# Two-layer conditioned transformer with mixers and a product-key expert feed-forward

A Trainium2 kernel in raw Bass, and a series of changes to it. Each change is traced through the code, then its result is given.

Each pass of `Fori(0, DEPTH)` runs one layer over 384 tokens, and the printed parts are mostly its product-key expert feed-forward. The sync engine streams weights through the four slots of `wring`, the tensor engine transposes and multiplies, the scalar engine evacuates PSUM, makes the high halves and applies the gelu, and the vector engine makes the low halves and routes tokens to experts. Gates and activations go through `gate_dram` and `act_dram`, and come back in groups of four expert blocks for the output products, which are summed in `acc`. Buffers of successive phases share SBUF bytes from `arena` on. Order between engines comes from hand-placed semaphores, whose `Signal` counts may start with a credit for buffers that are free at the start.

## The inputs

The reference program's inputs, by name, type and shape:

~~~text
x_prompt: float32 [1, 128, 1024]
x_sample: float32 [1, 256, 1024]
c: float32 [1, 1024]
cache_k: float32 [1, 2, 8, 128, 64]
cache_v: float32 [1, 2, 8, 128, 64]
c_ctx: float32 [1024]
norm1_g: float32 [2, 1024]
norm2_g: float32 [2, 1024]
w_ada: float32 [2, 1024, 6144]
b_ada: float32 [2, 6144]
w_in: float32 [2, 1024, 2560]
conv_w: float32 [2, 3, 256]
pool_w: float32 [2, 4, 64, 64]
pool_scale: float32 [2, 256]
rpb: float32 [2, 8, 15, 31]
w_out: float32 [2, 1024, 1024]
peer_wq: float32 [2, 1024, 2048]
peer_subkeys: float32 [2, 8, 2, 128, 128]
peer_u: float32 [2, 16384, 1024]
peer_v: float32 [2, 16384, 1024]
final_g: float32 [1024]
~~~

## The kernel

This version passes the check below. Parts that the changes do not touch are left out, as marked.

~~~python
from contextlib import ExitStack
import numpy as np
import concourse.bass as bass
from concourse import mybir
F32 = mybir.dt.float32
F32R = mybir.dt.float32r
U32 = mybir.dt.uint32
BF16 = mybir.dt.bfloat16
ALU = mybir.AluOpType
ACT = mybir.ActivationFunctionType
AX = mybir.AxisListType
P = 128
D = 1024
KC = D // P
DEPTH = 2
TCTX, TLAT = 128, 256
T = TCTX + TLAT
TB = T // P
SEGS = ((0, TCTX), (TCTX, T))
EPS = 1e-6
WCOLS = 256
AW = D // 4
CW = D // 2
NH, HD = 8, 64
SCALE = HD ** -0.5
GRID = 64
ROWS = TLAT // GRID
NCOLS = 16
DR, DC = 15, 31
TPW = 2 * GRID - 1
KEYS = TLAT + 128
PAD = 8
PW = T + 4 * PAD
SEG_AT = (PAD, TCTX + 3 * PAD)
PH, TOPK, NK = 8, 16, 128
HP = 2 * PH
NB = NK
G = 4
NG = NB // G
NEG = -3.0e38
ROW_ADA, ROW_G1, ROW_G2, ROW_PS, ROW_CONV, ROW_FG, NROWS = 0, 48, 56, 64, 66, 72, 80
SH1, SC1, GT1, SH2, SC2, GT2 = (KC * i for i in range(6))
C_ID, C_ONE, C_IOTA, C_FLIP, C_MASK, C_RCNT = 0, 128, 256, 384, 512, 576
NCONST = C_RCNT + 2 * T
N_ADA, N_IN, N_OUT, N_WQ = 24, 10, 4, 8
# ... lines 46 to 48 left out
W_SK0 = W_WQ0 + N_WQ
W_PER = W_SK0 + 2
WR = 4
U_PER = NB // 2
V_PER = 2 * NG
assert W_PER % WR == 0 and U_PER % WR == 0 and V_PER % WR == 0
FILLS = (W_PER + U_PER + V_PER) // WR
TOPK_STEPS, GATE_STEPS = 16, 16
EXP_STEP = 11
ROUTE_STEPS = 15
BASE = 16512
class Signal:
    def __init__(self, nc, ctx, name, per, credit=0):
        self.sem = ctx.enter_context(nc.semaphore(name))
        self.per, self.credit = per, credit
    def at(self, l, k):
        return l * self.per + (self.credit + k)
class Chain:
    def __init__(self, eng, sig, base, per):
        self.eng, self.sem, self.base, self.per, self.n = eng, sig.sem, base, per, 0
    def then(self, ins, passed=None):
        self.n += 1
        ins.then_inc(self.sem, 1)
        self.eng.wait_ge(self.sem, self.base + self.n)
        if passed is not None:
            self.eng.sem_inc(passed.sem, 1)
    def close(self):
        assert self.n == self.per, (self.n, self.per)
def build(nc, x_prompt, x_sample, c, cache_k, cache_v, c_ctx, norm1_g, norm2_g, w_ada, b_ada, w_in, conv_w,
# ... lines 78 to 80 left out
    place = [BASE]
    def at(name, shape, dtype=F32, offset=None):
        size = (2 if dtype == BF16 else 4) * int(np.prod(shape[1:]))
        if offset is None:
            offset = place[0]
            place[0] += -(-size // 32) * 32
        assert offset + size <= nc.sbuf_usable_end, (name, offset + size)
        return nc.alloc_sbuf_tensor_at(name, list(shape), dtype, offset=offset)
# ... lines 89 to 120 left out
    prT = at("prT", [P, 2, 3, P])
    c_nat = at("c_nat", [16, P])
    mix_cst = at("mix_cst", [P, NCONST - C_FLIP])
    place[0] = arena
    h_hi = at("h_hi", [P, KC, T], F32R)
    h_lo = at("h_lo", [P, KC, T], F32R)
    u_hi = at("u_hi", [P, 2, KC, P], F32R)
    u_lo = at("u_lo", [P, 2, KC, P], F32R)
    act_h = at("act_h", [P, 2, T])
    s_sb = at("s_sb", [P, HP, NK])
    s_all = at("s_all", [P, TB - 1, HP, NK])
    top_s = at("top_s", [P, HP, TOPK])
    top_iu = at("top_iu", [P, HP, TOPK], U32)
    best = at("best", [P, PH, TOPK])
    best_iu = at("best_iu", [P, PH, TOPK], U32)
    part = at("part", [P, 2, PH, TOPK])
    picked = at("picked", [P, 3, PH * TOPK])
    gsum = at("gsum", [P, 2, PH])
    one_a = at("one_a", [P, 2, P, 4], BF16)
    one_e = at("one_e", [P, 2, P, 4], BF16)
    one_b = at("one_b", [P, 2, 3, P, 4], BF16)
    g_all = at("g_all", [P, NK, P])
    pq = at("pq", [P, HP, T], offset=place[0] - 4 * NK * P)
    skT = at("skT", [P, HP, NK], offset=place[0] - 4 * NK * P + 4 * HP * T)
    h_at = BASE + 4 * C_FLIP + 4 * KC * T
    left = at("left", [P, HP, NK], offset=h_at)
    pickT = at("pickT", [P, 5, P], BF16, offset=h_at + 4 * HP * NK)
    gres = at("gres", [P, 2, P], offset=h_at + 4 * HP * NK + 10 * P)
    top_i = at("top_i", [P, HP, TOPK], offset=h_at + 4 * HP * NK + 18 * P)
    place[0] = arena
    v_hi = at("v_hi", [P, 4, 512], F32R)
    v_lo = at("v_lo", [P, 4, 512], F32R)
    w_hi = at("w_hi", [P, 2 * G, T], F32R)
    w_lo = at("w_lo", [P, 2 * G, T], F32R)
    gate2 = at("gate2", [P, 2, G, T])
    act2 = at("act2", [P, 2, G, T])
    w32 = at("w32", [P, 2, T])
    acc = at("acc", [P, TB, D])
    y_nat = at("y_nat", [P, TB, D], offset=arena)
    ps = ctx.enter_context(nc.psum_tensor([P, 8, 512], F32))
    tab_dram = nc.dram_tensor("bias_scratch", (NH * DR, TPW), F32)
    gate_dram = nc.dram_tensor("gate_scratch", (NK, P, T), F32).ap()
    act_dram = nc.dram_tensor("act_scratch", (NB, P, T), F32).ap()
# ... lines 164 to 170 left out
    def S(name, per, credit=0):
        return Signal(nc, ctx, name, per, credit)
# ... lines 173 to 214 left out
    NU = 3 * NH
# ... lines 216 to 225 left out
    xo_evac = S("xo_evac", KC, credit=2)
    pq_mm = S("pq_mm", HP)
    pq_evac = S("pq_evac", HP, credit=2)
    sk_mm = S("sk_mm", 4)
    sk_evac = S("sk_evac", 4)
    sc_mm = S("sc_mm", 4 * TB)
    sc_evac = S("sc_evac", 4 * TB)
    s_next = S("s_next", TB, credit=1)
    route_ch = S("route_ch", ROUTE_STEPS * TB)
    s_free = S("s_free", TB)
    gexp_in = S("gexp_in", TB)
    gexp_rdy = S("gexp_rdy", TB)
    pk_rdy = S("pk_rdy", TB)
    pk_mm = S("pk_mm", TB)
    pk_evac = S("pk_evac", TB)
    NQ = T // 4
    pt_ch = S("pt_ch", 4 * TB)
    oe_ch = S("oe_ch", NQ)
    one_rdy = S("one_rdy", NQ)
    gq_mm = S("gq_mm", NQ, credit=2)
    gq_evac = S("gq_evac", NQ, credit=2)
    g_st = S("g_st", 16 * TB, credit=16)
    hh_rdy = S("hh_rdy", 1)
    hl_rdy = S("hl_rdy", 1)
    ut_mm = S("ut_mm", 2 * NB)
    uhi_rdy = S("uhi_rdy", 2 * NB)
    ulo_rdy = S("ulo_rdy", 2 * NB, credit=2)
    h_mm = S("h_mm", NB, credit=2)
    gelu_rdy = S("gelu_rdy", NB, credit=2)
    act_st = S("act_st", 16 * NB)
    act_free = S("act_free", NB, credit=2)
    ga_ld = [S(f"ga_ld{i}", 32 * (NG // 2)) for i in range(2)]
    w32_rdy = S("w32_rdy", NB)
    whi_rdy = S("whi_rdy", NB)
    wlo_rdy = S("wlo_rdy", NB)
    NV = 2 * NB
# ... lines 262 to 276 left out
    def seg_cols(v):
        return slice(SEGS[v][0], SEGS[v][1])
    def unit(n):
        head, b = divmod(n, 3)
        return head, b, (3 if b else 1), slice(b * P, (b + 1) * P)
    def output_units(eng, unit_step):
        with eng.Fori(0, NG // 2 - 1) as i:
            for n in range(4 * G):
                unit_step(i, n, False)
        for n in range(4 * G):
            unit_step(NG // 2 - 1, n, True)
    @block.sync
    def _(sp):
# ... lines 290 to 295 left out
        with sp.Fori(0, DEPTH) as l:
# ... lines 297 to 305 left out
            for n in range(W_PER):
                for first, count, src in ((0, N_ADA, w_ada), (W_IN0, N_IN, w_in), (W_OUT0, N_OUT, w_out),
                                          (W_WQ0, N_WQ, peer_wq)):
                    if first <= n < first + count:
                        tile = src[l].rearrange("(k p) n -> p k n", p=P)[:, :, (n - first) * WCOLS:
                                                                         (n - first + 1) * WCOLS]
                        dst = wring[:, n % WR]
                if n >= W_SK0:
                    tile = peer_subkeys[l].rearrange("h q k d -> k (h q) d")[:, (n - W_SK0) * 8:
                                                                             (n - W_SK0 + 1) * 8]
                    dst = wring[:, n % WR].rearrange("p k n -> p (k n)")[:, 0:8 * P] \
                        .rearrange("p (s d) -> p s d", s=8)
                if n < WR:
                    sp.wait_ge(vlo_rdy.sem, vlo_rdy.at(l, G * (n + 1 - WR)))
                else:
                    sp.wait_ge(w_used.sem, w_used.at(l, n + 1 - WR))
                sp.dma_start(dst, tile).then_inc(w_ld[n % WR].sem, 16)
            def load_u(n, slot):
                sp.dma_start(wring[:, slot].rearrange("p k n -> p (k n)").rearrange("p (b d) -> p b d", b=2),
                             peer_u[l, bass.ds(n * (2 * P), 2 * P)].rearrange("(b p) d -> p b d", b=2)) \
                  .then_inc(w_ld[slot].sem, 16)
            def store_gates(tb):
                sp.wait_ge(gq_evac.sem, gq_evac.at(l, 0) + (tb + 1) * (NQ // TB))
                sp.dma_start(gate_dram[:, :, bass.ds(tb * P, P)].rearrange("a b t -> b a t"), g_all[:]) \
                  .then_inc(g_st.sem, 16)
            for n in range(WR):
                sp.wait_ge(w_used.sem, w_used.at(l, W_PER + n + 1 - WR))
                load_u(n, n)
            def more_u(i):
                for s in range(WR):
                    sp.wait_ge(ut_mm.sem, ut_mm.at(l, 0) + (i * (4 * WR) + 4 * (s + 1 - WR)))
                    load_u(i * WR + s, s)
            with sp.Fori(0, TB) as tb:
                for k in range(4):
                    more_u(tb * 4 + (k + 1))
                store_gates(tb)
            for k in range(3):
                more_u(4 * TB + 1 + k)
            def load_ga(g, buf):
                for dst, src in ((gate2, gate_dram), (act2, act_dram)):
                    sp.dma_start(dst[:, buf], src[bass.ds(g * G, G)].rearrange("b e t -> e b t")) \
                      .then_inc(ga_ld[buf].sem, 16)
            def load_v(g, half, slot):
                sp.dma_start(wring[:, slot].rearrange("p k n -> p (k n)").rearrange("p (b d) -> p b d", b=G),
                             peer_v[l, bass.ds(g * (G * P), G * P), half * 512:(half + 1) * 512]
                             .rearrange("(b p) d -> p b d", b=G)).then_inc(w_ld[slot].sem, 16)
            sp.wait_ge(g_st.sem, g_st.at(l, 16 * TB))
            sp.sem_inc(sp_passed.sem, 1)
            for n in range(WR):
                sp.wait_ge(ut_mm.sem, ut_mm.at(l, 2 * NB + 4 * (n + 1 - WR)))
                load_v(n // 2, n % 2, n)
            sp.wait_ge(act_st.sem, act_st.at(l, 16 * NB))
            sp.wait_ge(h_mm.sem, h_mm.at(l, NB))
            load_ga(0, 0)
            load_ga(1, 1)
            def group_loads(g, n, ga=True):
                if ga:
                    sp.wait_ge(w32_rdy.sem, l * NB + (g - 1) * G)
                    load_ga(g, n)
                for half in range(2):
                    slot = 2 * n + half
                    sp.wait_ge(vlo_rdy.sem, l * NV + (g * (2 * G) + (G * (half - 3) + vlo_rdy.credit)))
                    load_v(g, half, slot)
            with sp.Fori(1, NG // 2) as i:
                for n in range(2):
                    group_loads(i * 2 + n, n)
        for tb, dst in ((0, y_prompt[0]), (1, y_sample[0, 0:P]), (2, y_sample[0, P:2 * P])):
            sp.wait_ge(fo_evac.sem, 2 * (tb + 1))
            sp.dma_start(dst, y_nat[:, tb]).then_inc(y_st.sem, 16)
        sp.wait_ge(y_st.sem, 16 * TB)
    @block.gpsimd
    def _(pool):
        pool.sem_inc(act_free.sem, act_free.credit)
        nc.gpsimd.memset(pool_blk[:], 0.0).then_inc(zero_rdy.sem, 1)
        pool.wait_ge(zero_rdy.sem, 1)
        pool.sem_inc(pool_passed.sem, 1)
        with pool.Fori(0, DEPTH) as l:
            pool.wait_ge(xa_evac.sem, xa_evac.at(l, 0))
            pool.sem_inc(pool_passed.sem, 1)
            pool.wait_ge(xi_evac.sem, 2 * TB)
            pool.sem_inc(pool_passed.sem, 1)
            pool.dma_start(mix_cst[:], consts[:, C_FLIP:]).then_inc(mix_ld.sem, 16)
            nc.gpsimd.memset(bias_tab[:], 0.0)
            nc.gpsimd.memset(pool_in[:], 0.0).then_inc(pad_rdy.sem, 1)
            pool.wait_ge(pad_rdy.sem, pad_rdy.at(l, 1))
            pool.sem_inc(pool_passed.sem, 1)
            pool.dma_start(bias_tab[0:NH * DR, GRID - NCOLS:GRID - NCOLS + DC],
                           rpb[l].rearrange("h r c -> (h r) c")).then_inc(tab_ld.sem, 16)
            for g in range(4):
                half = slice((g % 2) * 64, (g % 2) * 64 + 64)
                pool.dma_start(pool_blk[half, g // 2, half], pool_w[l, g]).then_inc(poolw_ld.sem, 16)
            pool.dma_start(cK[:].rearrange("m (h d) -> m h d", h=NH), cache_k[0, l].rearrange("h m d -> m h d")) \
# ... lines 398 to 427 left out
            with pool.Fori(0, NB // 2) as i:
                for b in range(2):
                    pool.wait_ge(gelu_rdy.sem, l * NB + (i * 2 + (b + 1 + gelu_rdy.credit)))
                    pool.sem_inc(pool_passed.sem, 1)
                    pool.dma_start(act_dram[i * 2 + b], act_h[:, b]).then_inc(act_st.sem, 16)
                    pool.wait_ge(act_st.sem, (l * NB + (i * 2 + (b + 1))) * 16)
                    pool.sem_inc(act_free.sem, 1)
            pool.wait_ge(g_st.sem, g_st.at(l, 16 * TB))
            pool.sem_inc(pool_passed.sem, 1)
            nc.gpsimd.memset(acc[:], 0.0).then_inc(acc_zero.sem, 1)
    @block.tensor
    def _(pe):
        for sig in (vec_tr, gq_mm, h_mm, v_mm):
            pe.sem_inc(sig.sem, sig.credit)
        def sums(N):
            pe.wait_ge(sq_rdy.sem, N + 1)
            for k in range(KC):
                last = nc.tensor.matmul(ps[:, 5, 0:T], ones, h[:, k], start=(k == 0), stop=(k == KC - 1))
            last.then_inc(sum_mm.sem, 1)
# ... lines 447 to 455 left out
        with pe.Fori(0, DEPTH) as l:
# ... lines 457 to 461 left out
            def tile_in(n):
                pe.wait_ge(w_ld[n % WR].sem, w_ld[n % WR].at(l, 16 * (n // WR + 1)))
                return wring[:, n % WR]
            for n in range(N_ADA):
# ... lines 466 to 472 left out
            def column_blocks(tiles, first, mm, evac, src):
                for n in tiles:
                    w = tile_in(n)
                    for b in range(2):
                        m = 2 * (n - first) + b
                        pe.wait_ge(evac.sem, evac.at(l, m - 1))
                        for k in range(KC):
                            last = nc.tensor.matmul(ps[:, m % 2, 0:T], w[:, k, b * P:(b + 1) * P], src[:, k],
                                                    start=(k == 0), stop=(k == KC - 1))
                        last.then_inc(mm.sem, 1)
                    pe.wait_ge(mm.sem, mm.at(l, m + 1))
                    pe.sem_inc(w_used.sem, 1)
# ... lines 485 to 569 left out
            def route_scores(tb):
                for n in range(4):
                    if tb:
                        pe.wait_ge(sc_evac.sem, sc_evac.at(l, 4 * (tb - 1) + n + 1))
                    for k in range(4):
                        hp = 4 * n + k
                        last = nc.tensor.matmul(ps[:, n, k * P:(k + 1) * P], pq[:, hp, tb * P:(tb + 1) * P],
                                                skT[:, hp], start=True, stop=True)
                    last.then_inc(sc_mm.sem, 1)
            pe.wait_ge(pq_evac.sem, pq_evac.at(l, HP))
            pe.wait_ge(sk_evac.sem, sk_evac.at(l, 4))
            for tb in range(TB):
                route_scores(tb)
            def hidden_step(jb, s, transpose=True):
                J = l * NB + (jb * 8 + s)
                if transpose:
                    slot, b = ((s + 1) // 2) % WR, (s + 1) % 2
                    if b == 0:
                        pe.wait_ge(w_ld[slot].sem, (l * FILLS + (jb + (W_PER // WR + (s + 1) // 8 + 1))) * 16)
                    rows = wring[:, slot].rearrange("p k n -> p (k n)")
                    for hh in range(2):
                        pe.wait_ge(ulo_rdy.sem, 2 * J + (hh + 3))
                        for k in range(4):
                            at_ = b * D + (4 * hh + k) * P
                            last = nc.tensor.transpose(ps[:, 3 + hh, k * P:(k + 1) * P], rows[:, at_:at_ + P], ident)
                        last.then_inc(ut_mm.sem, 1)
                if s >= 0:
                    pe.wait_ge(ulo_rdy.sem, 2 * J + (2 + ulo_rdy.credit))
                    pe.wait_ge(gelu_rdy.sem, J + 1)
                    for k in range(KC):
                        for n, (u, hx) in enumerate(((u_hi, h_lo), (u_hi, h_hi), (u_lo, h_hi))):
                            last = nc.tensor.matmul(ps[:, 5 + s % 2, 0:T], u[:, s % 2, k], hx[:, k],
                                                    start=(k == 0 and n == 0), stop=(k == KC - 1 and n == 2))
                    last.then_inc(h_mm.sem, 1)
            pe.wait_ge(sc_evac.sem, sc_evac.at(l, 4 * TB))
            pe.wait_ge(hl_rdy.sem, hl_rdy.at(l, 1))
            hidden_step(0, -1)
            with pe.Fori(0, TB) as tb:
# ... lines 608 to 613 left out
                with pe.Fori(0, GATE_STEPS // 8) as i:
                    for s in range(8):
                        hidden_step(tb * 4 + (i + 2), s)
                        for a in range(2):
                            Q = (l * TB + tb) * (P // 4) + (i * 16 + (2 * s + a))
                            pe.wait_ge(one_rdy.sem, Q + 1)
                            pe.wait_ge(gq_evac.sem, Q + 1)
                            for k in range(4):
                                for n in range(3):
# ... lines 623 to 630 left out
            def unit_step(i, n, last_units):
                M = l * NV + (i * (4 * G) + n)
                group, half, b = n // (2 * G), (n // G) % 2, n % G
                bank = 3 * half
                pe.wait_ge(vlo_rdy.sem, M + (1 + vlo_rdy.credit))
                pe.wait_ge(wlo_rdy.sem, l * NB + (i * (2 * G) + (group * G + b + 1)))
                if b == 0:
                    pe.wait_ge(ac_evac.sem, l * (2 * NG) + (i * 4 + (2 * group + half + 1)))
                for tb in range(TB):
                    cols = slice(tb * P, (tb + 1) * P)
                    for k, (w, v) in enumerate(((w_hi, v_lo), (w_hi, v_hi), (w_lo, v_hi))):
                        last = nc.tensor.matmul(ps[:, bank + tb], w[:, group * G + b, cols], v[:, n % 4],
                                                start=(b == 0 and k == 0), stop=(b == G - 1 and k == 2))
                last.then_inc(v_mm.sem, 1)
            pe.wait_ge(gelu_rdy.sem, gelu_rdy.at(l, NB))
            pe.wait_ge(gq_evac.sem, gq_evac.at(l, NQ))
            pe.wait_ge(pk_evac.sem, pk_evac.at(l, TB))
            pe.sem_inc(pe_passed.sem, 1)
            output_units(pe, unit_step)
            for k in range(KC):
                pe.wait_ge(ac_evac.sem, ac_evac.at(l, 2 * NG))
                pe.wait_ge(xa_evac.sem, xa_evac.at(l, k - 1))
                for tb in range(TB):
                    last = nc.tensor.transpose(ps[:, k % 2, tb * P:(tb + 1) * P], acc[:, tb, k * P:(k + 1) * P],
# ... lines 655 to 666 left out
    def _(act):
# ... lines 668 to 694 left out
        with act.Fori(0, DEPTH) as l:
            act.wait_ge(vec_tr.sem, vec_tr.at(l, 1))
            nc.scalar.copy(vecs[:], ps[:, 7, 0:NROWS]).then_inc(vec_rdy.sem, 1)
            act.wait_ge(xi_evac.sem, 2 * TB)
            act.wait_ge(xa_evac.sem, xa_evac.at(l, 0))
# ... lines 700 to 719 left out
            act.wait_ge(kc_mm.sem, kc_mm.at(l, 1))
            nc.scalar.copy(k_out[:], ps[:, 5]).then_inc(kc_evac.sem, 1)
            act.wait_ge(ck_mm.sem, ck_mm.at(l, 1))
            nc.scalar.copy(cKT[:].rearrange("p k m -> p (k m)"), ps[:, 6]).then_inc(ck_evac.sem, 1)
            for n in range(NU + 2):
                if n < NU:
# ... lines 726 to 748 left out
            act.wait_ge(h_rdy.sem, h_rdy.at(l, 2))
            nc.scalar.copy(h_hi[:], h[:]).then_inc(hh_rdy.sem, 1)
            for m in range(HP):
                act.wait_ge(pq_mm.sem, pq_mm.at(l, m + 1))
                nc.scalar.copy(pq[:, m], ps[:, m % 2, 0:T]).then_inc(pq_evac.sem, 1)
            for n in range(4):
                act.wait_ge(sk_mm.sem, sk_mm.at(l, n + 1))
# ... lines 756 to 763 left out
            def hidden_step(jb, s, transpose=True, gelu=True):
                J = l * NB + (jb * 8 + s)
                if gelu:
                    p = (s - 1) % 2
                    act.wait_ge(h_mm.sem, J + h_mm.credit)
                    act.wait_ge(act_free.sem, J)
                    nc.scalar.activation(act_h[:, p], ps[:, 5 + p, 0:T], ACT.Gelu_apprx_tanh) \
                        .then_inc(gelu_rdy.sem, 1)
                if transpose:
                    for hh in range(2):
                        act.wait_ge(ut_mm.sem, 2 * J + (hh + 3))
                        act.wait_ge(h_mm.sem, J + h_mm.credit)
                        nc.scalar.copy(u_hi[:, (s + 1) % 2, 4 * hh:4 * hh + 4],
                                       ps[:, 3 + hh].rearrange("p (k e) -> p k e", e=P)).then_inc(uhi_rdy.sem, 1)
            hidden_step(0, -1, gelu=False)
            def last_gelu(jb):
                act.wait_ge(h_mm.sem, l * NB + (jb * 8 + h_mm.credit))
                act.wait_ge(act_free.sem, l * NB + jb * 8)
                nc.scalar.activation(act_h[:, 1], ps[:, 6, 0:T], ACT.Gelu_apprx_tanh).then_inc(gelu_rdy.sem, 1)
            with act.Fori(0, TB) as tb:
                for s in range(TOPK_STEPS):
                    hidden_step(tb * 4, s, gelu=s > 0)
                    if s == EXP_STEP:
                        act.wait_ge(gexp_in.sem, l * TB + tb + 1)
                        nc.scalar.activation(picked[:, 2], picked[:, 2], ACT.Exp).then_inc(gexp_rdy.sem, 1)
                act.wait_ge(pk_mm.sem, l * TB + tb + 1)
                nc.scalar.copy(pickT[:, 0:2], ps[:, 2, 0:2 * P].rearrange("p (k t) -> p k t", k=2))
                nc.scalar.copy(gres[:, 0], ps[:, 2, 2 * P:3 * P]).then_inc(pk_evac.sem, 1)
                act.wait_ge(s_free.sem, l * TB + tb + 1)
                nc.scalar.copy(s_sb[:], s_all[:, (tb + 1) // 2]).then_inc(s_next.sem, 1)
                act.wait_ge(g_st.sem, (l * TB + (tb + 1)) * 16)
                with act.Fori(0, GATE_STEPS // 8) as i:
                    for s in range(8):
                        hidden_step(tb * 4 + (i + 2), s)
                        for a in range(2):
                            Q = (l * TB + tb) * (P // 4) + (i * 16 + (2 * s + a))
                            act.wait_ge(gq_mm.sem, Q + (1 + gq_mm.credit))
                            nc.scalar.copy(g_all[:, :, bass.ds(i * 64 + (8 * s + 4 * a), 4)],
                                           ps[:, a].rearrange("p (t i) -> p i t", t=4)).then_inc(gq_evac.sem, 1)
                last_gelu(tb * 4 + 4)
            with act.Fori(4 * TB, NB // 8 - 1) as jb:
                for s in range(8):
                    hidden_step(jb, s, gelu=s > 0)
                last_gelu(jb + 1)
            for s in range(8):
                hidden_step(NB // 8 - 1, s, transpose=s < 7, gelu=s > 0)
            last_gelu(NB // 8)
            def v_hi_step(i, n, lap=0):
                M = l * NV + (i * (4 * G) + n)
                n = n % (4 * G)
                tile = n // G
                act.wait_ge(w_ld[tile].sem, (l * FILLS + (i + ((W_PER + U_PER) // WR + 1 + lap))) * 16)
                act.wait_ge(v_mm.sem, M + 1)
                nc.scalar.copy(v_hi[:, n % 4], wring[:, tile].rearrange("p k n -> p (k n)")
                               [:, (n % G) * 512:(n % G + 1) * 512]).then_inc(vhi_rdy.sem, 1)
            def w_hi_step(B, at_, p):
                act.wait_ge(w32_rdy.sem, l * NB + (B + 1))
                nc.scalar.copy(w_hi[:, at_], w32[:, p]).then_inc(whi_rdy.sem, 1)
            act.wait_ge(g_st.sem, g_st.at(l, 16 * TB))
            act.wait_ge(act_free.sem, act_free.at(l, NB))
            v_hi_step(0, 0)
            v_hi_step(0, 1)
            for b in range(G):
                w_hi_step(b, b, b % 2)
            def unit_step(i, n, last_units):
                if not (last_units and n >= 4 * G - 2):
                    v_hi_step(i, n + 2, (n + 2) // (4 * G))
                if n % 2 == 0 and not (last_units and n >= 2 * G):
                    b = n // 2 + G
                    w_hi_step(i * (2 * G) + b, b % (2 * G), b % 2)
            output_units(act, unit_step)
        act.wait_ge(xa_evac.sem, xa_evac.at(DEPTH, 0))
        norm(2 * DEPTH, None, None)
        for n in range(2 * TB):
            tb, half = divmod(n, 2)
            bank = (0, 1, 2, 3, 4, 6)[n]
            act.wait_ge(fo_mm.sem, n + 1)
            nc.scalar.copy(y_nat[:, tb, half * 512:(half + 1) * 512], ps[:, bank]).then_inc(fo_evac.sem, 1)
    @block.vector
    def _(dve):
        for sig in (xo_evac, ulo_rdy, vlo_rdy, ac_evac, xa_evac):
            dve.sem_inc(sig.sem, sig.credit)
        V = nc.vector
        def norm(N):
# ... lines 848 to 859 left out
        def add_gated(gate_row, bank, k, evac):
            for v in range(2):
                last = V.scalar_tensor_tensor(x[:, k, seg_cols(v)], ps[:, bank, seg_cols(v)],
                                              mods[:, gate_row + k, v:v + 1], x[:, k, seg_cols(v)],
                                              ALU.mult, ALU.add)
            last.then_inc(evac.sem, 1)
        dve.wait_ge(const_ld.sem, 48)
        V.tensor_copy(iota4[:], iota.unsqueeze(2).to_broadcast([P, P, 4])).then_inc(iota_rdy.sem, 1)
        with dve.Fori(0, DEPTH) as l:
            norm(2 * l)
# ... lines 870 to 883 left out
            def tap(w, b):
                return vecs[:, ROW_CONV + 2 * w + b:ROW_CONV + 2 * w + b + 1]
# ... lines 886 to 942 left out
            dve.wait_ge(hh_rdy.sem, hh_rdy.at(l, 1))
            V.tensor_tensor(h_lo[:], h[:], h_hi[:].bitcast(F32), ALU.subtract).then_inc(hl_rdy.sem, 1)
            def hidden_step(jb, s):
                J = l * NB + (jb * 8 + s)
                for hh in range(2):
                    dve.wait_ge(uhi_rdy.sem, 2 * J + (hh + 3))
                    part_ = slice(4 * hh, 4 * hh + 4)
                    V.tensor_tensor(u_lo[:, (s + 1) % 2, part_], ps[:, 3 + hh].rearrange("p (k e) -> p k e", e=P),
                                    u_hi[:, (s + 1) % 2, part_].bitcast(F32), ALU.subtract) \
                        .then_inc(ulo_rdy.sem, 1)
            hidden_step(0, -1)
            with dve.Fori(0, TB) as tb:
                B = l * TB + tb
                ch = Chain(dve, route_ch, B * ROUTE_STEPS, ROUTE_STEPS)
                dve.wait_ge(sc_evac.sem, sc_evac.at(l, 4))
                dve.wait_ge(s_next.sem, B + 1)
                dve.wait_ge(iota_rdy.sem, 1)
                dve.sem_inc(dve_passed.sem, 1)
                for n in range(HP):
                    last = V.max(top_s[:, n, 0:8], s_sb[:, n])
                ch.then(last)
                hidden_step(tb * 4, 0)
                for n in range(HP):
                    last = V.match_replace(left[:, n], top_s[:, n, 0:8], s_sb[:, n], NEG)
                ch.then(last)
                hidden_step(tb * 4, 1)
                for n in range(HP):
                    V.max_index(top_iu[:, n, 0:8], top_s[:, n, 0:8], s_sb[:, n])
                hidden_step(tb * 4, 2)
                for n in range(HP):
                    last = V.max(top_s[:, n, 8:16], left[:, n])
                ch.then(last)
                hidden_step(tb * 4, 3)
                for n in range(HP):
                    last = V.max_index(top_iu[:, n, 8:16], top_s[:, n, 8:16], left[:, n])
                ch.then(last)
                hidden_step(tb * 4, 4)
                tops = top_s[:].rearrange("p (h q) k -> p h q k", q=2)
                cand = s_sb[:].rearrange("p (h q) (a b) -> p h (q a) b", q=2, b=TOPK)
                ch.then(V.tensor_tensor(cand, tops[:, :, 0].unsqueeze(3).to_broadcast([P, PH, TOPK, TOPK]),
                                        tops[:, :, 1].unsqueeze(2).to_broadcast([P, PH, TOPK, TOPK]), ALU.add))
# ... lines 984 to 1037 left out
                V.reduce_sum(picked[:, 1], picks[1].rearrange("p h a b -> p (h a) b"), AX.X) \
                    .then_inc(pk_rdy.sem, 1)
                hidden_step(tb * 4, 14)
                hidden_step(tb * 4, 15)
                dve.wait_ge(pk_evac.sem, B + 1)
                ch = Chain(dve, pt_ch, B * 4, 4)
                ch.then(V.tensor_copy(pickT[:, 2], gres[:, 0]))
                ch.then(V.tensor_tensor(gres[:, 1], gres[:, 0], pickT[:, 2], ALU.subtract))
                ch.then(V.tensor_copy(pickT[:, 3], gres[:, 1]))
                ch.then(V.tensor_tensor(pickT[:, 4], gres[:, 1], pickT[:, 3], ALU.subtract), dve_passed)
                ch.close()
                with dve.Fori(0, GATE_STEPS // 8) as i:
                    for s in range(8):
                        for a in range(2):
                            Q = B * (P // 4) + (i * 16 + (2 * s + a))
                            tok = bass.ds(i * 64 + (8 * s + 4 * a), 4)
                            def per_token(row):
                                return pickT[:, row, tok].unsqueeze(1).to_broadcast([P, P, 4])
                            dve.wait_ge(gq_mm.sem, Q + 1)
                            V.tensor_tensor(one_e[:, a], iota4[:], per_token(0), ALU.is_equal) \
                                .then_inc(oe_ch.sem, 1)
                            V.tensor_tensor(one_a[:, a], iota4[:], per_token(1), ALU.is_equal)
                            dve.wait_ge(oe_ch.sem, Q + 1)
                            for k in range(3):
                                last = V.tensor_tensor(one_b[:, a, k], one_e[:, a], per_token(2 + k), ALU.mult)
                            last.then_inc(one_rdy.sem, 1)
                        hidden_step(tb * 4 + (i + 2), s)
            with dve.Fori(4 * TB, NB // 8 - 1) as jb:
                for s in range(8):
                    hidden_step(jb, s)
            for s in range(7):
                hidden_step(NB // 8 - 1, s)
            def v_lo_step(i, n):
                M = l * NV + (i * (4 * G) + n)
                n = n % (4 * G)
                dve.wait_ge(vhi_rdy.sem, M + 1)
                V.tensor_tensor(v_lo[:, n % 4], wring[:, n // G].rearrange("p k n -> p (k n)")
                                [:, (n % G) * 512:(n % G + 1) * 512], v_hi[:, n % 4].bitcast(F32),
                                ALU.subtract).then_inc(vlo_rdy.sem, 1)
            def w_mult(B, buf, b, p):
                V.tensor_tensor(w32[:, p], act2[:, buf, b], gate2[:, buf, b], ALU.mult).then_inc(w32_rdy.sem, 1)
            def w_lo_step(B, at_, p):
                dve.wait_ge(whi_rdy.sem, l * NB + (B + 1))
                V.tensor_tensor(w_lo[:, at_], w32[:, p], w_hi[:, at_].bitcast(F32), ALU.subtract) \
                    .then_inc(wlo_rdy.sem, 1)
            v_lo_step(0, 0)
            v_lo_step(0, 1)
            dve.wait_ge(ga_ld[0].sem, ga_ld[0].at(l, 32))
            for b in range(G):
                w_mult(b, 0, b, b % 2)
                w_lo_step(b, b, b % 2)
            dve.wait_ge(acc_zero.sem, acc_zero.at(l, 1))
            dve.sem_inc(dve_passed.sem, 1)
            def add_sums(i, e):
                half = e % 2
                dve.wait_ge(v_mm.sem, l * NV + (i * (4 * G) + (G * (e + 1) + v_mm.credit)))
                dve.wait_ge(ac_evac.sem, l * (2 * NG) + (i * 4 + (e + 1)))
                for tb in range(TB):
                    cols = slice(half * 512, (half + 1) * 512)
                    last = V.tensor_tensor(acc[:, tb, cols], acc[:, tb, cols], ps[:, 3 * half + tb], ALU.add)
                last.then_inc(ac_evac.sem, 1)
            def unit_step(i, n, last_units):
                next_w = n % 2 == 0 and not (last_units and n >= 2 * G)
                b = n // 2 + G
                B = i * (2 * G) + b
                if next_w:
                    buf = (b // G) % 2
                    if b % G == 0:
                        dve.wait_ge(ga_ld[buf].sem, (l * (NG // 2) + (i + (b // (2 * G) + 1))) * 32)
                    w_mult(B, buf, b % G, b % 2)
                if not (last_units and n >= 4 * G - 2):
                    v_lo_step(i, n + 2)
                if next_w:
                    w_lo_step(B, b % (2 * G), b % 2)
                if n % G == 1 and n >= G:
                    add_sums(i, n // G - 1)
                if n == 4 * G - 1:
                    add_sums(i, 3)
# ... lines 1116 to 1140 left out
INS = ["x_prompt", "x_sample", "c", "cache_k", "cache_v", "c_ctx", "norm1_g", "norm2_g", "w_ada", "b_ada",
       "w_in", "conv_w", "pool_w", "pool_scale", "rpb", "w_out", "peer_wq", "peer_subkeys", "peer_u",
       "peer_v", "final_g"]
OUTS = [(1, TCTX, D), (1, TLAT, D), (1, DEPTH, NH, TCTX, HD), (1, DEPTH, NH, TCTX, HD)]
def kernel(**inputs):
# ... lines 1146 to 1151 left out
    for name in INS + ["consts"]:
        a = _np.ascontiguousarray(constants() if name == "consts" else inputs[name])
        arrays[f"in_{name}_dram"] = a
        args.append(nc.dram_tensor(f"in_{name}_dram", a.shape, _mybir.dt.from_np(a.dtype), kind="ExternalInput").ap())
    for i, shape in enumerate(OUTS):
        args.append(nc.dram_tensor(f"out_{i}_dram", shape, F32, kind="ExternalOutput").ap())
# ... lines 1158 to 1161 left out
~~~

## The check

Each version is built for the chip and then run in the instruction-level simulator with its race detector on. The run must end, and the outputs must be finite and agree with the reference within bounds. A version can fail by a data race (a PSUM bank conflict among them), a semaphore race, a deadlock, NaN or inf, wrong values, a read of memory that it has not written, or a refusal by the build. The simulator fills memory that was never written with NaN and refuses most reads of bytes that still belong to an earlier tile.

## Change 1, to the kernel above

~~~diff
--- before.py
+++ after.py
@@ -127,8 +127,8 @@
     u_hi = at("u_hi", [P, 2, KC, P], F32R)
     u_lo = at("u_lo", [P, 2, KC, P], F32R)
     act_h = at("act_h", [P, 2, T])
-    s_sb = at("s_sb", [P, HP, NK])
-    s_all = at("s_all", [P, TB - 1, HP, NK])
+    s_all = at("s_all", [P, TB, HP, NK])
+    s_sb = at("s_sb", [P, HP, NK], offset=place[0] - 4 * HP * NK)
     top_s = at("top_s", [P, HP, TOPK])
     top_iu = at("top_iu", [P, HP, TOPK], U32)
     best = at("best", [P, PH, TOPK])
@@ -790,7 +790,7 @@
                 nc.scalar.copy(pickT[:, 0:2], ps[:, 2, 0:2 * P].rearrange("p (k t) -> p k t", k=2))
                 nc.scalar.copy(gres[:, 0], ps[:, 2, 2 * P:3 * P]).then_inc(pk_evac.sem, 1)
                 act.wait_ge(s_free.sem, l * TB + tb + 1)
-                nc.scalar.copy(s_sb[:], s_all[:, (tb + 1) // 2]).then_inc(s_next.sem, 1)
+                nc.scalar.copy(s_sb[:], s_all[:, tb]).then_inc(s_next.sem, 1)
                 act.wait_ge(g_st.sem, (l * TB + (tb + 1)) * 16)
                 with act.Fori(0, GATE_STEPS // 8) as i:
                     for s in range(8):
~~~

The change gives `s_all` a third slot, lays `s_sb` over that last slot, and makes the scalar engine refill `s_sb` from `s_all[:, tb]`. Two things are to be checked: whether each slot that the refill reads holds the scores the next block needs, and whether the copy at the last `tb`, where source and destination share bytes, is ordered against every other access to `s_sb`.

The refill's index runs 0, 1, 2 where `(tb + 1) // 2` ran 0, 1, 1. At `tb` 0 and 1 it therefore reads the same slots as the version it starts from, and token blocks 1 and 2 get their scores. With TB = 3 the refill at `tb` = 2 has no later block of the layer to serve. It reads slot 2, an index that `[P, TB - 1, HP, NK]` did not have, and the diff adds a reader for it but no writer.

`s_sb` takes 4 * 16 * 128 = 8192 bytes and is placed at `place[0] - 4 * HP * NK`, which is exactly slot 2. The wait on `s_free` and the increment of `s_next` around the copy are unchanged, so engine order is not what breaks. In every pass the vector engine writes all 2048 elements through `cand`, a view of `s_sb`, so the bytes belong to `s_sb`.

At `tb` = 2 the copy reads those bytes as `s_all[:, tb]`, and the simulator refuses the read. By address each value would only be copied onto itself.

Verdict: it reads memory that it has not written, or goes out of bounds.

Result: the version read memory that it had not written, or went out of bounds.

~~~text
RuntimeError: Attempt to read data for sbuf tensor s_all_88 (id: 45) accessed memory that's potentially conflicting with
  - s_sb_89 (line 88, 
~~~

## Change 2, to the kernel above

~~~diff
--- before.py
+++ after.py
@@ -956,7 +956,6 @@
                 ch = Chain(dve, route_ch, B * ROUTE_STEPS, ROUTE_STEPS)
                 dve.wait_ge(sc_evac.sem, sc_evac.at(l, 4))
                 dve.wait_ge(s_next.sem, B + 1)
-                dve.wait_ge(iota_rdy.sem, 1)
                 dve.sem_inc(dve_passed.sem, 1)
                 for n in range(HP):
                     last = V.max(top_s[:, n, 0:8], s_sb[:, n])
@@ -1044,7 +1043,7 @@
                 ch.then(V.tensor_copy(pickT[:, 2], gres[:, 0]))
                 ch.then(V.tensor_tensor(gres[:, 1], gres[:, 0], pickT[:, 2], ALU.subtract))
                 ch.then(V.tensor_copy(pickT[:, 3], gres[:, 1]))
-                ch.then(V.tensor_tensor(pickT[:, 4], gres[:, 1], pickT[:, 3], ALU.subtract), dve_passed)
+                ch.then(V.tensor_tensor(pickT[:, 4], gres[:, 1], pickT[:, 3], ALU.subtract))
                 ch.close()
                 with dve.Fori(0, GATE_STEPS // 8) as i:
                     for s in range(8):
~~~

The change removes the vector engine's wait on `iota_rdy` and the `dve_passed` increment that followed the last step of the `pt_ch` chain. Two things are to be checked: whether the write of `iota4` is still ordered before the `is_equal` operations that read it, and whether every wait and ordering that relies on `dve_passed` still holds without that increment.

`V.tensor_copy(iota4[:], ...)` is issued on the vector engine ahead of its `Fori(0, DEPTH)`. Its printed readers, the two `ALU.is_equal` lines, run on the same engine in the gate loop. Between them stand at least thirty-two `V.max` instructions, the `Chain.then` waits on `route_ch` and four more on `pt_ch`, each for a vector instruction issued after the copy. The Trainium skill (page "VectorE: DVE Perf Modes") describes the stale same-engine read between consecutive operations, and says that a semaphore or one intervening DVE op removes it. `iota4` is therefore in place when it is read.

In `Chain.then`, `self.eng.wait_ge(self.sem, self.base + self.n)` comes before `if passed is not None:`. Without the argument, the fourth step still waits for `pt_ch` to reach B * 4 + 4, so `pickT[:, 4]` is complete before `per_token(2 + k)` reads it. `one_b` is handed to the tensor engine by `one_rdy`, and the next write of `pickT[:, 0:2]` waits on `pk_mm`. The dropped `sem_inc` moved a count that no printed wait names and that stands behind none of these orders.

Verdict: it passes the check.

Result: the version passed the check.

## Change 3, to the kernel above

~~~diff
--- before.py
+++ after.py
@@ -375,7 +375,6 @@
         sp.wait_ge(y_st.sem, 16 * TB)
     @block.gpsimd
     def _(pool):
-        pool.sem_inc(act_free.sem, act_free.credit)
         nc.gpsimd.memset(pool_blk[:], 0.0).then_inc(zero_rdy.sem, 1)
         pool.wait_ge(zero_rdy.sem, 1)
         pool.sem_inc(pool_passed.sem, 1)
~~~

The change removes the increment by which the gpsimd engine gives `act_free` its starting credit. Two things are to be checked: whether the `act_free` wait before the first gelu in `hidden_step` can be met before any store of `act_h` has finished, and whether the later count `act_free.at(l, NB)` is still reached by the increments that remain.

In layer 0 the scalar engine's first gelu is in `hidden_step(tb * 4, s, gelu=s > 0)` at `tb` = 0, s = 1, so J = 1. It handles expert block 0, writes `act_h[:, 0]`, and first passes `act.wait_ge(act_free.sem, J)`, which asks for 1. With the credit line gone, `act_free` starts at 0. What still raises it is gpsimd's `pool.sem_inc(act_free.sem, 1)`, which follows the store of a block.

For block 0 gpsimd first waits for `gelu_rdy` to reach 0 + (0 + 1 + 2) = 3. Two of these are the signal's credit, and the third is given by the gelu of block 0 when it completes. So that gelu waits for `act_free`, `act_free` waits for the store of block 0, and the store waits for that gelu. Neither engine moves again.

The later count fails as well: `act_free.at(l, NB)` is 130 in layer 0, while the gpsimd loop gives 64 * 2 = 128. That wait follows all the gelus in the scalar engine's stream, so the circle at block 0 is met first.

Verdict: it deadlocks.

Result: the version deadlocked.

~~~text
DeadlockException: Deadlock detected!
simulate(): machine quiescent with 15 timeline(s) still parked — deadlock:
  Core 0: ACT waits for PL, PL waits for ACT.
  The program has branches, so an instruction said to be still to come may never run.
  Core 0: ACT is stuck at I-6425 (Activation, kernel.py:769): act_free (Sem184) is 0 and must be >= 1. PL I-1249 (EventSemaphore, just after kernel.py:431) would add 1, but comes 4 instructions after I-1236, where PL is stuck; 1 more instruction would add to it.
  Core 0: PL is stuck at I-1236 (EventSemaphore, just before kernel.py:431): gelu_rdy (Sem182) is 2 and must be >= 3. ACT I-6425 (Activation, kernel.py:769) would add 1, but ACT is stuck at it; 39 more instructions would add to it.
  Core 0: PE is stuck at I-2998 (Matmult, kernel.py:593): ulo_rdy (Sem180) is 6 and must be
~~~

## Change 4, to the kernel above

~~~diff
--- before.py
+++ after.py
@@ -805,9 +805,6 @@
                 for s in range(8):
                     hidden_step(jb, s, gelu=s > 0)
                 last_gelu(jb + 1)
-            for s in range(8):
-                hidden_step(NB // 8 - 1, s, transpose=s < 7, gelu=s > 0)
-            last_gelu(NB // 8)
             def v_hi_step(i, n, lap=0):
                 M = l * NV + (i * (4 * G) + n)
                 n = n % (4 * G)
@@ -819,12 +816,13 @@
             def w_hi_step(B, at_, p):
                 act.wait_ge(w32_rdy.sem, l * NB + (B + 1))
                 nc.scalar.copy(w_hi[:, at_], w32[:, p]).then_inc(whi_rdy.sem, 1)
-            act.wait_ge(g_st.sem, g_st.at(l, 16 * TB))
-            act.wait_ge(act_free.sem, act_free.at(l, NB))
-            v_hi_step(0, 0)
-            v_hi_step(0, 1)
-            for b in range(G):
-                w_hi_step(b, b, b % 2)
+            for s in range(8):
+                hidden_step(NB // 8 - 1, s, transpose=s < 7, gelu=s > 0)
+                if s < G:
+                    w_hi_step(s, s, s % 2)
+                if s in (5, 6):
+                    v_hi_step(0, s - 5)
+            last_gelu(NB // 8)
             def unit_step(i, n, last_units):
                 if not (last_units and n >= 4 * G - 2):
                     v_hi_step(i, n + 2, (n + 2) // (4 * G))
~~~

The change interleaves the scalar engine's first `w_hi_step` and `v_hi_step` calls with its last eight hidden steps and drops its waits on `g_st` and `act_free` there. Two things are to be checked: whether `w32_rdy` can reach each awaited count without hidden steps that the scalar engine still owes, and whether the bytes of `v_hi` and `w_hi` are free when written.

`w_hi_step(0, 0, 0)` now follows the scalar engine's `hidden_step(15, 0)` and, in layer 0, waits for `w32_rdy` to reach 1. The producer is `w_mult` on the vector engine, which comes after all of `for s in range(7): hidden_step(NB // 8 - 1, s)`. There the step s = 1 has J = 121 and waits for `uhi_rdy` at 2 * 121 + 3 = 245. The scalar engine gives two counts per transposing step, and J = -1 to 120 makes 122 steps, so 244. The next count is in its own `hidden_step(15, 1)`, behind the wait on `w32_rdy`. The scalar engine waits for `w_mult`, the vector engine waits for `uhi_rdy`, and neither moves.

The bytes are wrong too. Counted from `arena`, `h_lo` covers 12288 to 24576 and `w_hi` starts at 16384, so `w_hi[:, 0]` lies inside `h_lo`. `v_hi` starts on `h_hi`. The tensor engine still needs both up to block 127, and the old place after `last_gelu(NB // 8)`, with the dropped waits, had held these writes back. The deadlock is met first, because the copy into `w_hi` is the instruction that waits.

Verdict: it deadlocks.

Result: the version deadlocked.

~~~text
DeadlockException: Deadlock detected!
simulate(): machine quiescent with 15 timeline(s) still parked — deadlock:
  Core 0: ACT waits for DVE, DVE waits for ACT.
  The program has branches, so an instruction said to be still to come may never run.
  Core 0: ACT is stuck at I-7383 (TensorCopy, kernel.py:818): w32_rdy (Sem187) is 0 and must be >= 1. DVE I-9886 (TensorTensor, kernel.py:1076) would add 1, but comes 28 instructions after I-9806, where DVE is stuck; 15 more instructions would add to it.
  Core 0: DVE is stuck at I-9806 (TensorTensor, kernel.py:948): uhi_rdy (Sem179) is 244 and must be >= 245. ACT I-6387 (TensorCopy, kernel.py:776) adds 1 on each pass of its loop, and ACT is stuck in that loop at I-7383; 79 more instructions would add to it.
  Core 0: PL is stuck at I-1237 (EventSemaphore, just before kernel.py:4
~~~

## Change 5, to the kernel above

~~~diff
--- before.py
+++ after.py
@@ -55,6 +55,8 @@
 FILLS = (W_PER + U_PER + V_PER) // WR
 TOPK_STEPS, GATE_STEPS = 16, 16
 EXP_STEP = 11
+PIECES = 8
+ALONE = NB - 8
 ROUTE_STEPS = 15
 BASE = 16512
 class Signal:
@@ -127,6 +129,7 @@
     u_hi = at("u_hi", [P, 2, KC, P], F32R)
     u_lo = at("u_lo", [P, 2, KC, P], F32R)
     act_h = at("act_h", [P, 2, T])
+    hidden_end = place[0]
     s_sb = at("s_sb", [P, HP, NK])
     s_all = at("s_all", [P, TB - 1, HP, NK])
     top_s = at("top_s", [P, HP, TOPK])
@@ -147,7 +150,7 @@
     pickT = at("pickT", [P, 5, P], BF16, offset=h_at + 4 * HP * NK)
     gres = at("gres", [P, 2, P], offset=h_at + 4 * HP * NK + 10 * P)
     top_i = at("top_i", [P, HP, TOPK], offset=h_at + 4 * HP * NK + 18 * P)
-    place[0] = arena
+    place[0] = hidden_end
     v_hi = at("v_hi", [P, 4, 512], F32R)
     v_lo = at("v_lo", [P, 4, 512], F32R)
     w_hi = at("w_hi", [P, 2 * G, T], F32R)
@@ -244,7 +247,7 @@
     one_rdy = S("one_rdy", NQ)
     gq_mm = S("gq_mm", NQ, credit=2)
     gq_evac = S("gq_evac", NQ, credit=2)
-    g_st = S("g_st", 16 * TB, credit=16)
+    g_st = S("g_st", 16 * PIECES * TB, credit=16)
     hh_rdy = S("hh_rdy", 1)
     hl_rdy = S("hl_rdy", 1)
     ut_mm = S("ut_mm", 2 * NB)
@@ -324,23 +327,28 @@
                 sp.dma_start(wring[:, slot].rearrange("p k n -> p (k n)").rearrange("p (b d) -> p b d", b=2),
                              peer_u[l, bass.ds(n * (2 * P), 2 * P)].rearrange("(b p) d -> p b d", b=2)) \
                   .then_inc(w_ld[slot].sem, 16)
-            def store_gates(tb):
-                sp.wait_ge(gq_evac.sem, gq_evac.at(l, 0) + (tb + 1) * (NQ // TB))
-                sp.dma_start(gate_dram[:, :, bass.ds(tb * P, P)].rearrange("a b t -> b a t"), g_all[:]) \
+            def store_gates(tb, piece):
+                keys = slice(piece * (NK // PIECES), (piece + 1) * (NK // PIECES))
+                sp.dma_start(gate_dram[keys, :, bass.ds(tb * P, P)].rearrange("a b t -> b a t"), g_all[:, keys]) \
                   .then_inc(g_st.sem, 16)
             for n in range(WR):
                 sp.wait_ge(w_used.sem, w_used.at(l, W_PER + n + 1 - WR))
                 load_u(n, n)
-            def more_u(i):
+            def more_u(i, gates_of=None, piece=0):
                 for s in range(WR):
                     sp.wait_ge(ut_mm.sem, ut_mm.at(l, 0) + (i * (4 * WR) + 4 * (s + 1 - WR)))
                     load_u(i * WR + s, s)
+                    if gates_of is not None:
+                        store_gates(gates_of, piece + s)
+            more_u(1)
+            more_u(2)
             with sp.Fori(0, TB) as tb:
-                for k in range(4):
-                    more_u(tb * 4 + (k + 1))
-                store_gates(tb)
-            for k in range(3):
-                more_u(4 * TB + 1 + k)
+                more_u(tb * 4 + 3)
+                more_u(tb * 4 + 4)
+                sp.wait_ge(gq_evac.sem, gq_evac.at(l, 0) + (tb + 1) * (NQ // TB))
+                more_u(tb * 4 + 5, tb, 0)
+                more_u(tb * 4 + 6, tb, WR)
+            more_u(4 * TB + 3)
             def load_ga(g, buf):
                 for dst, src in ((gate2, gate_dram), (act2, act_dram)):
                     sp.dma_start(dst[:, buf], src[bass.ds(g * G, G)].rearrange("b e t -> e b t")) \
@@ -642,7 +650,6 @@
                         last = nc.tensor.matmul(ps[:, bank + tb], w[:, group * G + b, cols], v[:, n % 4],
                                                 start=(b == 0 and k == 0), stop=(b == G - 1 and k == 2))
                 last.then_inc(v_mm.sem, 1)
-            pe.wait_ge(gelu_rdy.sem, gelu_rdy.at(l, NB))
             pe.wait_ge(gq_evac.sem, gq_evac.at(l, NQ))
             pe.wait_ge(pk_evac.sem, pk_evac.at(l, TB))
             pe.sem_inc(pe_passed.sem, 1)
@@ -791,7 +798,7 @@
                 nc.scalar.copy(gres[:, 0], ps[:, 2, 2 * P:3 * P]).then_inc(pk_evac.sem, 1)
                 act.wait_ge(s_free.sem, l * TB + tb + 1)
                 nc.scalar.copy(s_sb[:], s_all[:, (tb + 1) // 2]).then_inc(s_next.sem, 1)
-                act.wait_ge(g_st.sem, (l * TB + (tb + 1)) * 16)
+                act.wait_ge(g_st.sem, (l * TB + tb) * (16 * PIECES) + g_st.credit)
                 with act.Fori(0, GATE_STEPS // 8) as i:
                     for s in range(8):
                         hidden_step(tb * 4 + (i + 2), s)
@@ -805,9 +812,6 @@
                 for s in range(8):
                     hidden_step(jb, s, gelu=s > 0)
                 last_gelu(jb + 1)
-            for s in range(8):
-                hidden_step(NB // 8 - 1, s, transpose=s < 7, gelu=s > 0)
-            last_gelu(NB // 8)
             def v_hi_step(i, n, lap=0):
                 M = l * NV + (i * (4 * G) + n)
                 n = n % (4 * G)
@@ -819,12 +823,13 @@
             def w_hi_step(B, at_, p):
                 act.wait_ge(w32_rdy.sem, l * NB + (B + 1))
                 nc.scalar.copy(w_hi[:, at_], w32[:, p]).then_inc(whi_rdy.sem, 1)
-            act.wait_ge(g_st.sem, g_st.at(l, 16 * TB))
-            act.wait_ge(act_free.sem, act_free.at(l, NB))
-            v_hi_step(0, 0)
-            v_hi_step(0, 1)
-            for b in range(G):
-                w_hi_step(b, b, b % 2)
+            for s in range(8):
+                hidden_step(NB // 8 - 1, s, transpose=s < 7, gelu=s > 0)
+                if s < G:
+                    w_hi_step(s, s, s % 2)
+                if s in (5, 6):
+                    v_hi_step(0, s - 5)
+            last_gelu(NB // 8)
             def unit_step(i, n, last_units):
                 if not (last_units and n >= 4 * G - 2):
                     v_hi_step(i, n + 2, (n + 2) // (4 * G))
@@ -1065,8 +1070,6 @@
             with dve.Fori(4 * TB, NB // 8 - 1) as jb:
                 for s in range(8):
                     hidden_step(jb, s)
-            for s in range(7):
-                hidden_step(NB // 8 - 1, s)
             def v_lo_step(i, n):
                 M = l * NV + (i * (4 * G) + n)
                 n = n % (4 * G)
@@ -1080,12 +1083,16 @@
                 dve.wait_ge(whi_rdy.sem, l * NB + (B + 1))
                 V.tensor_tensor(w_lo[:, at_], w32[:, p], w_hi[:, at_].bitcast(F32), ALU.subtract) \
                     .then_inc(wlo_rdy.sem, 1)
-            v_lo_step(0, 0)
-            v_lo_step(0, 1)
-            dve.wait_ge(ga_ld[0].sem, ga_ld[0].at(l, 32))
-            for b in range(G):
-                w_mult(b, 0, b, b % 2)
-                w_lo_step(b, b, b % 2)
+            for s in range(8):
+                if s < 7:
+                    hidden_step(NB // 8 - 1, s)
+                if s == 0:
+                    dve.wait_ge(ga_ld[0].sem, ga_ld[0].at(l, 32))
+                if s < G:
+                    w_mult(s, 0, s, s % 2)
+                    w_lo_step(s, s, s % 2)
+                if s in (5, 6):
+                    v_lo_step(0, s - 5)
             dve.wait_ge(acc_zero.sem, acc_zero.at(l, 1))
             dve.sem_inc(dve_passed.sem, 1)
             def add_sums(i, e):
~~~

The change stores the gates in `PIECES` pieces between `peer_u` loads, moves the output buffers past `hidden_end`, and interleaves the first output steps with the last hidden steps. Two things are to be checked: whether `ga_ld[0]` can complete before the gelus that come after the first `w_hi_step`, and whether every `g_st` wait still covers all the pieces it stands for.

At s = 0 the vector engine, after `hidden_step(15, 0)`, waits for `ga_ld[0]` at 32, which is both DMAs of `load_ga(0, 0)`. The sync engine issues these only after four `load_v` calls, whose waits on `ut_mm` are 244, 248, 252 and 256, and after `act_st.at(l, 16 * NB)`, which needs all 128 gelus.

The tensor engine's step J leaves `ut_mm` at 2 * (J + 2), so 248 needs J = 122. The first transposes of that step wait for `ulo_rdy` at 2 * 122 + 3 = 247. The vector engine has given its credit of 2 and two per step for J = -1 to 120, so 246. Its next count is in `hidden_step(15, 1)`, behind `ga_ld[0]`. With `ut_mm` at 246, vector waits for sync, sync for tensor, and tensor for vector.

The `g_st` waits hold stale counts. Sync and gpsimd still wait for `g_st.at(l, 16 * TB)`, 64 in layer 0, which is 3 pieces of 24. The `load_ga` and the memset of `acc` that they guard both lie behind the circle, so the deadlock comes before either.

Verdict: it deadlocks.

Result: the version deadlocked.

~~~text
DeadlockException: Deadlock detected!
simulate(): machine quiescent with 15 timeline(s) still parked — deadlock:
  Core 0: DVE waits for SP, SP waits for PE, PE waits for DVE.
  The program has branches, so an instruction said to be still to come may never run.
  Core 0: DVE is stuck at I-9830 (TensorTensor, kernel.py:1081): ga_ld0 (Sem185) is 0 and must be >= 32. SP I-1027 (DMACopy, kernel.py:354) would add 16, but comes 9 instructions after I-10458, where SP is stuck; 3 more instructions would add to it.
  Core 0: SP is stuck at I-10458 (FusedRegOps, just before kernel.py:357): ut_mm (Sem178) is 246 and must be >= 248. PE I-2901 (Matmult, kernel.py:602) adds 1 on each pass of its loop, and PE is stuck in that loop at I-4962; 79 more instructions would add to it.
  Core 0: PE is stuck at I-4962 (Matmult, kernel.py:602): u
~~~
